# A change to a kernel

A Trainium2 kernel in Tile. Each change is traced through the code before it is run; then its result is given, and at the end why.

## The inputs

From the reference program:

~~~python
D_MODEL = 1024
BATCH = 1
SEQ = 2048
DEPTH = 1
D_MIX = D_MODEL
D_A = D_MIX // 2
D_B = D_MIX - D_A
CHUNK = 128
H_A = 4
HD_A = D_A // H_A
H_B = 4
HD_B = D_B // H_B
CONV_W = 31
D_FF = 4 * D_MODEL
IN_COLS = 2 * D_A + 2 * D_B
EPS = 1e-6
kernel_name = "hybrid_sgu_conformer_conv_block"
_drawn_inputs = setup_inputs
def setup_inputs(seed: int = 0) -> dict:
    key = jax.random.key(seed)
    ks = jax.random.split(key, 20)
    f32 = jnp.float32
    nrm = lambda k, shape, scale: jax.random.normal(k, shape, f32) * scale
    return {
        "x": jax.random.normal(ks[0], (BATCH, SEQ, D_MODEL), f32),
        "norm1_g": 1.0 + nrm(ks[1], (DEPTH, D_MODEL), 0.05),
        "w_in": nrm(ks[2], (DEPTH, D_MODEL, IN_COLS), D_MODEL ** -0.5),
        "sgu_ln_g": 1.0 + nrm(ks[3], (DEPTH, D_A), 0.05),
        "sgu_ln_b": nrm(ks[4], (DEPTH, D_A), 0.02),
        "sgu_w": nrm(ks[5], (DEPTH, H_A, CHUNK, CHUNK), CHUNK ** -0.5),
        "sgu_b": 1.0 + nrm(ks[6], (DEPTH, H_A, CHUNK), 0.1),
        "conv_w": nrm(ks[7], (DEPTH, CONV_W, D_B), CONV_W ** -0.5),
        "conv_b": nrm(ks[8], (DEPTH, D_B), 0.02),
        "conv_ln_g": 1.0 + nrm(ks[9], (DEPTH, D_B), 0.05),
        "conv_ln_b": nrm(ks[10], (DEPTH, D_B), 0.02),
        "w_out": nrm(ks[11], (DEPTH, D_MIX, D_MODEL), D_MIX ** -0.5),
        "norm2_g": 1.0 + nrm(ks[12], (DEPTH, D_MODEL), 0.05),
        "w_ff1": nrm(ks[13], (DEPTH, D_MODEL, D_FF), D_MODEL ** -0.5),
        "w_ff2": nrm(ks[14], (DEPTH, D_FF, D_MODEL), D_FF ** -0.5),
        "final_g": 1.0 + nrm(ks[15], (D_MODEL,), 0.05),
    }
def setup_inputs(seed=0):
    import zlib
    import numpy as np
    out = dict(_drawn_inputs(seed))
    spreads = {}
    factors = {'sgu_ln_g': 4.247,
     'sgu_ln_b': 24.792,
     'conv_b': 4.045,
     'conv_ln_b': 7.055,
     'conv_ln_g': 3.636,
     'sgu_b': 2.922}
    for name, (base, spread) in spreads.items():
        noise = np.random.default_rng([zlib.crc32(name.encode()), seed]).standard_normal(out[name].shape)
        drawn = base * np.exp(spread * noise) if base else spread * noise
        out[name] = __import__('jax').numpy.asarray(drawn.astype(out[name].dtype))
    for name, factor in factors.items():
        out[name] = (out[name] * factor).astype(out[name].dtype)
    return out
~~~

## The kernel

This version passes the check below.

~~~python
from contextlib import ExitStack
from itertools import chain
import concourse.bass as bass
import concourse.tile as tile
from concourse import mybir
from concourse.masks import make_identity
from concourse._compat import with_exitstack
F32 = mybir.dt.float32
F32R = mybir.dt.float32r
BF16 = mybir.dt.bfloat16
AF = mybir.ActivationFunctionType
ALU = mybir.AluOpType
P = 128
D = 1024
S = 2048
NB = 4
TB = 512
KD = D // P
NF = 32
TAPS = 31
HALO = TAPS - 1
EPS = 1e-6
V_G1, V_G2, V_LNG, V_LNB, V_CB, V_CG, V_CBE = 0, 8, 16, 20, 24, 28, 32
V_FG = 36
V_CW = 44
NV = V_CW + 4 * TAPS
SLOTS = 42
G_SLOTS = 8
T_SLOTS = 11
AHEAD = 3
W_AHEAD = 6
LAG = 1.5
SLACK = 2.0
ORDER = (1, 5, 6, 2, 7, 3, 4)
ORDER2 = (1, 2, 5, 6, 7, 3, 4)
class Clock:
    def __init__(self):
        self.time = 0.0
class Clocked:
    def __init__(self, engine, cost, clock=None):
        self.engine, self.cost, self.clock = engine, cost, clock or Clock()
    @property
    def time(self):
        return self.clock.time
    @time.setter
    def time(self, t):
        self.clock.time = t
    def __getattr__(self, name):
        op = getattr(self.engine, name)
        def call(out, *args, **kwargs):
            n = 1
            for d in out.shape[1:]:
                n *= d
            self.time += self.cost(n)
            return op(out, *args, **kwargs)
        return call
@with_exitstack
def hybrid_block_kernel(
    ctx: ExitStack,
    tc: tile.TileContext,
    x: bass.AP,
    xt: bass.AP,
    w_ct: bass.AP,
    w_v: bass.AP,
    w_o: bass.AP,
    w_1: bass.AP,
    w_2: bass.AP,
    sgu_wt: bass.AP,
    sgu_b: bass.AP,
    vecs: bass.AP,
    out: bass.AP,
):
    nc = tc.nc
    dve = Clocked(nc.vector, lambda n: 0.12 + n / 960.0)
    dsb = Clocked(nc.vector, lambda n: 0.15 + n / 640.0, dve.clock)
    gps = Clocked(nc.gpsimd, lambda n: 0.1 + n / 410.0)
    pe = Clocked(nc.tensor, lambda n: n / 2400.0)
    pe4 = Clocked(nc.tensor, lambda n: n / 1200.0, pe.clock)
    const = ctx.enter_context(tc.tile_pool(name="const", bufs=1))
    small = ctx.enter_context(tc.tile_pool(name="small", bufs=4))
    dram = ctx.enter_context(tc.tile_pool(name="dram", bufs=1, space=bass.MemoryType.DRAM))
    def pool(stack, name, bufs, psum=False):
        return stack.enter_context(tc.tile_pool(
            name=name, bufs=bufs, reuse_waits="tile",
            space=bass.MemoryType.PSUM if psum else bass.MemoryType.SB))
    slots = pool(ctx, "slots", SLOTS)
    gpool = pool(ctx, "gpool", G_SLOTS)
    t2 = pool(ctx, "t2", T_SLOTS)
    wsum = pool(ctx, "wsum", 4)
    banks = {}
    early = ctx.enter_context(ExitStack())
    banks["mm"] = pool(early, "ps_mm", 5, True)
    banks["cv"] = pool(early, "ps_cv", 1, True)
    banks["tp"] = pool(early, "ps_tp", 2, True)
    p_d = dram.tile([2, 4, P, 2, TB], F32, name="p_d")
    x1_d = dram.tile([NB, 4, P, 1024], F32, name="x1_d")
    f_d = [dram.tile([8, 4, P, 2, TB], F32, name=f"f_d{i}") for i in range(2)]
    w2_d = dram.tile([8, 7, 2, P, 2, 512], F32, name="w2_d")
    def slot(name, dtype=F32):
        return slots.tile([P, 1024], dtype, tag="s", name=name)
    def slot2(name):
        return slots.tile([P, 2, 512], F32R, tag="s", name=name)
    def tmp(name, dtype=F32):
        return t2.tile([P, 512], dtype, tag="tmp", name=name)
    def bank(kind, name):
        return banks[kind].tile([P, 512], F32, tag=kind, name=name)
    def mm_tile(name):
        return bank("mm", name)
    def tp_tile(name):
        return bank("tp", name)
    def tiny(name, n=4):
        return small.tile([P, n], F32, tag=f"{name}{n}", name=name)
    def act_pair(name):
        return slot(f"{name}_hi", F32R), slot(f"{name}_lo", F32R)
    def split(src, hi, lo):
        nc.scalar.copy(hi, src)
        n = src.shape[1]
        for e in (gps, dsb):
            e.time = max(e.time, pe.time - 3.0)
        e = gps if gps.time < max(pe.time + 5.0, dsb.time - 2.0) else dsb
        e.tensor_tensor(lo, src, hi.bitcast(F32), op=ALU.subtract)
    def split2(src, name):
        o = slot2(name)
        split(src, o[:, 0, :], o[:, 1, :])
        return o
    def halves(pair):
        return [(pair[0][:, a * 512:a * 512 + 512], pair[1][:, a * 512:a * 512 + 512])
                for a in range(2)]
    def mm3(ps, lhs, rhs, start, stop):
        (lh, ll), (rh, rl) = lhs, rhs
        for n, (a, b) in enumerate(((lh, rh), (lh, rl), (ll, rh))):
            pe.matmul(ps, a, b, start=start and n == 0, stop=stop and n == 2,
                      skip_group_check=True)
    def blk(hl, k):
        sl = slice(k * P, k * P + P)
        return hl[0][:, sl], hl[1][:, sl]
    def col_ap(c):
        return w_ct[c].rearrange("p k c -> p (k c)")
    stage_weights = {
        "g": [col_ap(c) for j in range(4) for c in (12 + j, 8 + j)],
        "v": [w_v[kp].rearrange("p a c -> p (a c)") for kp in range(4)]
        + [col_ap(j) for j in range(4)],
        "o": [w_o[n, a] for n in range(4) for a in range(2)],
    }
    stream = [ap for stage in "vgvgvgovgooo" for ap in stage_weights[stage]]
    raws, loaded = [], []
    taken = [0]
    def load_w(n):
        while len(raws) < min(n, len(stream)):
            raw = slot("raw")
            nc.sync.dma_start(raw, stream[len(raws)])
            raws.append(raw)
    def prefetch(n):
        while len(loaded) < min(n, len(stream)):
            load_w(len(loaded) + 1)
            hi, lo = act_pair("w")
            split(raws[len(loaded)], hi, lo)
            loaded.append((hi, lo))
            load_w(len(loaded) + 1)
    def next_w(ahead=AHEAD):
        prefetch(taken[0] + 1 + ahead)
        taken[0] += 1
        return loaded[taken[0] - 1]
    vec = const.tile([P, NV], F32, name="vec")
    nc.sync.dma_start(vec, vecs)
    ident = const.tile([P, P], F32, name="ident")
    make_identity(nc, ident)
    ones = const.tile([P, P], F32, name="ones")
    nc.vector.memset(ones, 1.0)
    nhalf = const.tile([P, 1], F32, name="nhalf")
    nc.vector.memset(nhalf, -0.5)
    wt = const.tile([P, 4, P], F32, name="wt")
    cbias = const.tile([P, 4, P], F32, name="cbias")
    def v(off, j):
        return vec[:, off + j:off + j + 1]
    def rsqrt(dst, src, mul):
        n = dst.shape[1]
        ve = tiny("ve")
        dve.tensor_scalar(ve[:, :n], src, mul, EPS, op0=ALU.mult, op1=ALU.add)
        nc.gpsimd.tensor_tensor(dst, ve[:, :n], nhalf.to_broadcast([P, n]), op=ALU.pow)
    def centre(mv, rs):
        rsqrt(rs, mv[:, :, 1], 1.0)
        nb = tiny("nb")
        dve.scalar_tensor_tensor(nb, mv[:, :, 0], -1.0, rs, op0=ALU.mult, op1=ALU.mult)
        return nb
    waiting, chains, tails = [], [], []
    def conv_chain(j, g, dst):
        acc = bank("cv", "acc")
        c = None
        for k in range(TAPS):
            cw = V_CW + j * TAPS + k
            w = vec[:, cw:cw + 1]
            if k == 0:
                dve.tensor_scalar(acc, g[:, 0:TB], w, v(V_CB, j), op0=ALU.mult, op1=ALU.add)
            else:
                if k == TAPS - 1:
                    c = tmp("c")
                dve.scalar_tensor_tensor(
                    acc if c is None else c, g[:, k:k + TB], w, acc, op0=ALU.mult, op1=ALU.add)
            yield
        tails.append([dve.time + LAG, conv_tail(j, c, dst)])
    def conv_tail(j, c, dst):
        pt = tp_tile("ct")
        st = small.tile([P, 4, 6], F32, tag="st", name="st")
        mv = small.tile([P, 4, 2], F32, tag="mv", name="mv")
        rs = tiny("rs")
        for i in range(4):
            pe4.transpose(pt[:, i * P:(i + 1) * P], c[:, i * P:(i + 1) * P], ident)
        for i in range(4):
            dve.bn_stats(st[:, i, :], pt[:, i * P:(i + 1) * P])
        for i in range(4):
            dve.bn_aggr(mv[:, i, :], st[:, i, :])
        nb = centre(mv, rs)
        yield dve.time + 2 * LAG
        for i in range(4):
            nc.scalar.activation(
                c[:, i * P:(i + 1) * P], pt[:, i * P:(i + 1) * P], AF.Identity,
                scale=rs[:, i:i + 1], bias=nb[:, i:i + 1])
        yield dve.time + LAG
        pb = tp_tile("cb")
        for i in range(4):
            pe4.transpose(pb[:, i * P:(i + 1) * P], c[:, i * P:(i + 1) * P], ident)
        y = dst.place(4 + j, "y")
        nc.scalar.activation(y, pb, AF.Silu, scale=v(V_CG, j), bias=v(V_CBE, j))
        dst.done(4 + j)
        yield None
    def background():
        for t in list(tails):
            if pe.time >= t[0]:
                t[0] = next(t[1])
                if t[0] is None:
                    tails.remove(t)
        while dve.time < pe.time - SLACK:
            while len(chains) < 1 and waiting:
                chains.append(waiting.pop(0))
            if not chains:
                dve.time = max(dve.time, pe.time - SLACK)
                return
            ch = chains.pop(0)
            if next(ch, 0) != 0:
                chains.append(ch)
    class Parts:
        def __init__(self, b):
            self.b, self.at, self.pairs, self.ready = b, [None] * KD, [None] * 4, set()
        def claim(self, *pairs):
            for p in pairs:
                if self.pairs[p] is None:
                    self.pairs[p] = slot("part")
                    for a in range(2):
                        self.at[2 * p + a] = self.pairs[p][:, a * 512:a * 512 + 512]
        def place(self, k, name):
            if self.b < 2:
                self.claim(k // 2)
            else:
                self.at[k] = tmp(name)
            return self.at[k]
        def done(self, k):
            self.ready.add(k)
            if self.b >= 2:
                nc.sync.dma_start(p_d[self.b - 2, k // 2, :, k % 2, :], self.at[k])
        def reload(self):
            for p in range(4):
                self.claim(p)
                nc.sync.dma_start(
                    self.pairs[p].rearrange("p (a t) -> p a t", a=2), p_d[self.b - 2, p])
                yield
    h = [[] for _ in range(NB)]
    parts = [Parts(b) for b in range(NB)]
    mix = [[] for _ in range(NB)]
    xr = [[] for _ in range(NB)]
    acc = [[] for _ in range(NB)]
    xt1 = [[] for _ in range(NB)]
    r2 = [const.tile([P, 4], F32, name=f"r2_{b}") for b in range(NB)]
    queue = []
    def tick(n=2):
        while n and queue:
            if next(queue[0], 0) == 0:
                queue.pop(0)
            else:
                n -= 1
        background()
    def drain():
        while queue:
            if next(queue[0], 0) == 0:
                queue.pop(0)
            elif waiting or chains or tails:
                pe.time += 0.1
                background()
    def norm1(b, r):
        ss = tiny("ss")
        xin = []
        def load(i):
            xin.append(slot("xin"))
            nc.sync.dma_start(xin[i], x[(4 * b + i) * P:(4 * b + i + 1) * P, :])
        load(0)
        for i in range(4):
            if i < 3:
                load(i + 1)
            yield
            junk = t2.tile([P, 1024], BF16, tag="tmp", name="junk")
            nc.scalar.activation(junk, xin[i], AF.Square, accum_out=ss[:, i:i + 1])
        rsqrt(r, ss, 1.0 / D)
    def spread(r, ps):
        dg = tmp("dg")
        n = r.shape[1]
        dsb.tensor_tensor(
            dg.rearrange("p (n t) -> p n t", t=P)[:, :n, :],
            ident.unsqueeze(1).to_broadcast([P, n, P]),
            r.unsqueeze(2).to_broadcast([P, n, P]), op=ALU.mult)
        yield
        pe4.matmul(ps, ones, dg[:, :n * P], start=True, stop=True)
    def make_h(b, h):
        r = tiny("r1")
        yield from norm1(b, r)
        yield
        ps = tp_tile("rbc")
        yield from spread(r, ps)
        hf = []
        def load(k):
            hf.append(tmp("hf"))
            nc.sync.dma_start(hf[k], xt[b, k // 2, :, k % 2, :])
        load(0)
        for k in range(KD):
            if k < KD - 1:
                load(k + 1)
            yield
            if k % 2 == 0:
                pair = halves(act_pair("h"))
            dve.scalar_tensor_tensor(
                hf[k], hf[k], v(V_G1, k), ps, op0=ALU.mult, op1=ALU.mult)
            split(hf[k], *pair[k % 2])
            h.append(pair[k % 2])
    def split_mix(src, mix):
        pair = None
        for k in range(KD):
            if k % 2 == 0:
                pair = halves(act_pair("m"))
            while k not in src.ready:
                yield
            split(src.at[k], *pair[k % 2])
            mix.append(pair[k % 2])
            yield
    def load_resid(b, kp):
        t = slot("xr")
        tc.keep_in_program_order(
            nc.sync.dma_start(t, xt[b, kp].rearrange("p a t -> p (a t)")))
        xt1[b].append(t)
        xr[b] += [t[:, 0:512], t[:, 512:1024]]
    def load_resids(b):
        for kp in range(4):
            load_resid(b, kp)
            yield
    def square_add(acc, src, last=False):
        sq = tmp("sq")[:, :src.shape[1]]
        nc.scalar.activation(sq, src, AF.Square)
        if not acc or last:
            acc.append(sq)
        else:
            gps.tensor_tensor(acc[0], acc[0], sq, op=ALU.add)
    def feature_sums(acc, n):
        pc = tp_tile("ssum")
        for i in range(n):
            for k, sq in enumerate(acc):
                pe4.matmul(pc[:, i:i + 1], sq[:, i * P:(i + 1) * P], ones[:, 0:1],
                           start=k == 0, stop=k == len(acc) - 1)
        return pc[:, :n]
    def token_rms(acc, r):
        yield
        rsqrt(r, feature_sums(acc, r.shape[1]), 1.0 / D)
    def columns(h, name):
        w = next_w()
        ps = mm_tile(name)
        for k in range(KD):
            mm3(ps, blk(w, k), h[k], k == 0, k == KD - 1)
        return ps
    halo = [None] * 4
    def stage_g(b, h, dst, late, r_rows=None):
        if b < 2:
            dst.claim(2, 3)
        for j in range(4):
            pg = columns(h, "pg")
            sg = tmp("sg")
            if r_rows is None:
                nc.scalar.activation(sg, pg, AF.Sigmoid)
            else:
                dve.tensor_tensor(sg, pg, r_rows, op=ALU.mult)
                nc.scalar.activation(sg, sg, AF.Sigmoid)
                nc.gpsimd.tensor_tensor(sg, sg, r_rows, op=ALU.mult)
            if late:
                late.pop()()
            tick()
            pv = columns(h, "pv")
            g = gpool.tile([P, HALO + TB], F32, tag="g", name="g")
            if b == 0:
                nc.gpsimd.memset(g[:, :HALO], 0.0)
            else:
                nc.gpsimd.tensor_copy(g[:, :HALO], halo[j])
            dve.tensor_tensor(g[:, HALO:], pv, sg, op=ALU.mult)
            if b < NB - 1:
                halo[j] = small.tile([P, HALO], F32, tag="halo", name="halo", bufs=5)
                nc.gpsimd.tensor_copy(halo[j], g[:, TB:])
            waiting.append(conv_chain(j, g, dst))
            tick()
    def stage_v(b, h, dst, r=None):
        ps = [mm_tile("pvv") for _ in range(4)]
        for kp in range(4):
            w = halves(next_w())
            for i in range(4):
                for a in range(2):
                    k = 2 * kp + a
                    mm3(ps[i], blk(h[k], i), w[a], k == 0, k == KD - 1)
            tick()
        mv = small.tile([P, 4, 2], F32, tag="mv", name="vmv")
        rs = tiny("rs")
        gv = []
        for i in range(4):
            gv.append(tmp("gv"))
            nc.scalar.activation(
                gv[i], ps[i], AF.Gelu, scale=1.0 if r is None else r[:, i:i + 1])
            st = small.tile([P, 6], F32, tag="vst", name="vst")
            dve.bn_stats(st, gv[i])
            dve.bn_aggr(mv[:, i, :], st)
        nb = centre(mv, rs)
        r_rows = None
        if r is not None:
            pr = tp_tile("rbc")
            for _ in spread(r, pr):
                pass
            r_rows = slot("r_rows")[:, :512]
            dve.tensor_copy(r_rows, pr)
        def gate(j, u):
            pm = tp_tile("sgu")
            for i in range(4):
                pe4.matmul(
                    pm[:, i * P:(i + 1) * P], gv[i][:, j * P:(j + 1) * P], wt[:, j, :],
                    start=True, stop=True)
            pm3 = pm.rearrange("p (c t) -> p c t", t=P)
            dve.scalar_tensor_tensor(
                pm3, pm3, v(V_LNG, j), cbias[:, j:j + 1, :].to_broadcast([P, 4, P]),
                op0=ALU.mult, op1=ALU.add)
            dve.tensor_tensor(u, pm, u, op=ALU.mult)
            dst.done(j)
        late = []
        for j in range(4):
            pu = columns(h, "pu")
            u = dst.place(j, "u")
            if r_rows is not None:
                dve.tensor_tensor(u, pu, r_rows, op=ALU.mult)
            nc.scalar.activation(u, pu if r_rows is None else u, AF.Gelu)
            if j == 0:
                for i in range(4):
                    nc.scalar.activation(
                        gv[i], gv[i], AF.Identity, scale=rs[:, i:i + 1], bias=nb[:, i:i + 1])
            else:
                gate(*late.pop())
            late.append((j, u))
            tick()
        return [lambda: gate(*late.pop())], r_rows
    def stage_o(b, n=1):
        for d in range(KD):
            w, ps = next_w(1), mm_tile("po")
            for k in range(KD):
                while len(mix[b]) <= k:
                    pe.time += 0.1
                    tick()
                mm3(ps, blk(w, (0, 4, 1, 5, 2, 6, 3, 7)[k]), mix[b][k], k == 0, k == KD - 1)
                if k == 3:
                    tick(n)
            dve.tensor_tensor(xr[b][d], ps, xr[b][d], op=ALU.add)
            square_add(acc[b], xr[b][d], d == KD - 1)
            if d % 2:
                nc.sync.dma_start(x1_d[b, d // 2], xt1[b][d // 2])
            tick(n)
        queue.append(token_rms(acc[b], r2[b]))
    xk = []
    for kp in range(4):
        load_w(min(kp + 1, 2))
        xk.append(slot("xk"))
        nc.sync.dma_start(xk[kp], xt[0, kp].rearrange("p a t -> p (a t)"))
    r0 = tiny("r1")
    stats = norm1(0, r0)
    next(stats)
    nc.sync.dma_start(wt, sgu_wt.rearrange("h s t -> s h t"))
    nc.sync.dma_start(cbias, sgu_b.unsqueeze(0).to_broadcast([P, 4, P]))
    nc.gpsimd.affine_select(
        out=wt, in_=wt, pattern=[[0, 4], [1, P]], compare_op=ALU.is_ge, fill=0.0,
        base=0, channel_multiplier=-1)
    for kp in range(4):
        prefetch(kp + 1)
        for a, hl in enumerate(halves(act_pair("h"))):
            xa = xk[kp][:, a * 512:a * 512 + 512]
            g1 = v(V_G1, 2 * kp + a)
            nc.scalar.activation(hl[0], xa, AF.Copy, scale=g1)
            dve.scalar_tensor_tensor(
                hl[1], xa, g1, hl[0].bitcast(F32), op0=ALU.mult, op1=ALU.subtract)
            h[0].append(hl)
    queue.append(stats)
    def make_cbias():
        for j in range(4):
            ps = tp_tile("rowsum")
            pe4.matmul(ps[:, :P], ones, wt[:, j, :], start=True, stop=True)
            dve.scalar_tensor_tensor(
                cbias[:, j, :], ps[:, :P], v(V_LNB, j), cbias[:, j, :], op0=ALU.mult, op1=ALU.add)
            yield
    queue.append(make_cbias())
    late, r_rows = stage_v(0, h[0], parts[0], r0)
    queue.append(make_h(1, h[1]))
    stage_g(0, h[0], parts[0], late, r_rows)
    drain()
    late, _ = stage_v(1, h[1], parts[1])
    queue.append(make_h(2, h[2]))
    stage_g(1, h[1], parts[1], late)
    drain()
    late, _ = stage_v(2, h[2], parts[2])
    queue.append(split_mix(parts[0], mix[0]))
    queue.append(load_resids(0))
    stage_g(2, h[2], parts[2], late)
    drain()
    queue.append(make_h(3, h[3]))
    stage_o(0)
    drain()
    late, _ = stage_v(3, h[3], parts[3])
    queue.append(split_mix(parts[1], mix[1]))
    queue.append(load_resids(1))
    stage_g(3, h[3], parts[3], late)
    drain()
    BANK = {1: ("y", True), 2: ("x", True), 5: ("z", True), 6: ("y", False), 7: ("y", False),
            3: ("z", False), 4: ("y", False)}
    INTO = {1: (0, 0), 2: (0, 0), 5: (1, 1), 6: (0, 1), 7: (1, 1), 3: (0, 1), 4: (1, 0)}
    class Stream:
        def __init__(self, gen):
            self.gen, self.made, self.ops = gen, 0, {}
        def upto(self, n):
            while self.made < n:
                item = next(self.gen, None)
                self.made += 1
                if item is not None:
                    self.ops[item[0]] = item[1]
        def get(self, key):
            while key not in self.ops:
                self.upto(self.made + 1)
            return self.ops.pop(key)
    def order_of(units):
        return ORDER if len(units) == 1 else ORDER2
    def left(src, units, tag):
        raw, s1 = {}, {}
        for i in order_of(units):
            for m in units:
                if i == 1:
                    raw[m] = [slot("wraw"), slot("wraw")]
                    for a in range(2):
                        nc.sync.dma_start(raw[m][a], src[m, a])
                (r11, r12), (r21, r22) = [(t[:, :512], t[:, 512:]) for t in raw[m]]
                if i == 5:
                    s1[m] = wsum.tile([P, 512], F32, tag="ws", name="ws")
                    dsb.tensor_tensor(s1[m], r21, r22, op=ALU.add)
                elif i == 6:
                    dsb.tensor_tensor(s1[m], s1[m], r11, op=ALU.subtract)
                elif i == 7:
                    dsb.tensor_tensor(r21, r11, r21, op=ALU.subtract)
                elif i == 3:
                    dsb.tensor_tensor(r12, r12, s1[m], op=ALU.subtract)
                s = {1: r11, 2: r12, 3: r12, 4: r22, 7: r21}.get(i)
                if s is None:
                    s = s1[m]
                yield (tag, m, i), split2(s, f"{tag}o")
    def right(b, i, j):
        (b11, b12), (b21, b22) = b
        def sub(out, x, y):
            dsb.tensor_tensor(out, x, y, op=ALU.subtract)
        if i == 5:
            sub(b11, b12, b11)
        elif i == 6:
            sub(b11, b22, b11)
        elif i == 7:
            sub(b12, b22, b12)
        elif i == 4:
            sub(b11, b21, b11)
        return {1: b11, 2: b21, 5: b11, 6: b11, 7: b12, 3: b22, 4: b11}[i]
    def product(i, m, bks, w, rhs):
        kind, first = BANK[i]
        if first:
            bks[m, kind] = mm_tile("p" + kind)
        ps = bks[m, kind]
        for j in range(4):
            mm3(ps, [w[:, n, j * P:(j + 1) * P] for n in range(2)],
                [rhs[j][:, n, :] for n in range(2)], first and j == 0, j == 3)
        return ps
    def multiply(tag, groups, rhs, out, after):
        bks = {}
        for g, units in enumerate(groups):
            for s, i in enumerate(order_of(units)):
                for m in units:
                    used[0] += 1
                    while None in rhs[i]:
                        tick(1)
                    w = wst.get((tag, m, i))
                    wst.upto(used[0] + W_AHEAD)
                    out(m, i, product(i, m, bks, w, rhs[i]))
                    beside()
                after(g == len(groups) - 1, s, i)
    UNITS = [[0, 1], *([m] for m in range(2, 14)), [14, 15]]
    used = [0]
    wst = Stream(chain(*[left(w_1, u, "u0") for u in UNITS], *[left(w_1, u, "u1") for u in UNITS]))
    def store_w2():
        for m in range(16):
            for key, o in left(w_2, [m], "w2"):
                nc.sync.dma_start(w2_d[m // 2, key[2] - 1, m % 2], o.bitcast(F32))
                yield (m, key[2]), True
    w2st = Stream(store_w2())
    pace = {"w2": 0.0, "done": 0.0}
    spare = []
    def beside(n=1):
        pace["done"] += pace["w2"]
        w2st.upto(min(int(pace["done"]), 112))
        for _ in range(n):
            if spare and next(spare[0], 0) == 0:
                spare.pop(0)
        tick(1)
    def quarter(tiles):
        return [[t[:, a * 512:a * 512 + 512] for t in tiles] for a in range(2)]
    def scale_rows(x, k, r):
        dve.scalar_tensor_tensor(x, x, v(V_G2, k), r, op0=ALU.mult, op1=ALU.mult)
    hops = [{i: [None] * 4 for i in ORDER} for _ in range(2)]
    def first_factors(pair):
        b, hop = 2 * pair, hops[pair]
        ps = tp_tile("rbc2")
        yield from spread(r2[b], ps)
        for j in range(4):
            for i in (1, 2):
                scale_rows(xr[b][2 * j + i - 1], 2 * j + i - 1, ps)
                hop[i][j] = split2(xr[b][2 * j + i - 1], "hop")
                yield
    def other_factors(pair):
        b, hop, b4 = 2 * pair, hops[pair], []
        ps = tp_tile("rbc2")
        yield from spread(r2[b + 1], ps)
        for j in range(4):
            b4.append([[xr[b + t][2 * j + a] for t in range(2)] for a in range(2)])
            scale_rows(xr[b + 1][2 * j], 2 * j, ps)
            hop[5][j] = split2(right(b4[j], 5, j), "hop")
            yield
        for i in ORDER2[3:]:
            for j in range(4):
                if i == 6:
                    scale_rows(xr[b + 1][2 * j + 1], 2 * j + 1, ps)
                hop[i][j] = split2(right(b4[j], i, j), "hop")
                yield
    queue.append(first_factors(0))
    stage_o(1)
    queue.append(other_factors(0))
    def up_out(pair):
        kept = {}
        def out(m, i, ps):
            blk_ = INTO[i]
            if i in (1, 5, 6):
                kept[m, blk_] = tmp("c")
                nc.scalar.copy(kept[m, blk_], ps)
                return
            if i == 4:
                c = tmp("c")
                nc.scalar.activation(c, ps, AF.Relu)
            else:
                c = kept.pop((m, blk_))
                dve.tensor_tensor(c, ps, c, op=ALU.add)
                nc.scalar.activation(c, c, AF.Relu)
            nc.scalar.activation(c, c, AF.Square)
            nc.sync.dma_start(f_d[pair][m // 2, 2 * blk_[0] + blk_[1], :, m % 2, :], c)
        return out
    def reopen_banks(phase, **count):
        early.close()
        st = ctx.enter_context(ExitStack())
        for kind, n in count.items():
            banks[kind] = pool(st, f"ps_{kind}_{phase}", n, True)
        return st
    def after_up0(last, s, i):
        pace["w2"] = 0.0 if last or queue else 0.45
        if waiting or chains:
            dve.time -= 0.4
        if last:
            if s == 0:
                queue.extend([parts[2].reload(), split_mix(parts[2], mix[2]), load_resids(2)])
            tick(2)
    multiply("u0", UNITS, hops[0], up_out(0), after_up0)
    queue.extend([parts[3].reload(), split_mix(parts[3], mix[3]), load_resids(3)])
    pace["w2"] = 0.4
    stage_o(2)
    queue.append(first_factors(1))
    stage_o(3)
    queue.append(other_factors(1))
    dn = {"x": [[] for _ in range(NB)]}
    def load_x1(b, kp):
        x = slot("x1")
        nc.sync.dma_start(x, x1_d[b, kp])
        dn["x"][b] += [x[:, 0:512], x[:, 512:1024]]
    DOWN = (1, 5, 6, 3, 7, 2, 4)
    STEPS = ([(1, j) for j in range(4)] + [(5, j) for j in range(3)] + [(6, j) for j in range(4)]
             + [(3, j) for j in range(3)] + [(5, 3)] + [(7, j) for j in range(4)] + [(3, 3)]
             + [(2, j) for j in range(4)] + [(4, j) for j in range(4)])
    LAST = {(0, 0): 2, (1, 1): 7, (0, 1): 3, (1, 0): 4}
    def f_ops(pair, n, ops, w2):
        fr = {}
        for i in (0, 1, 3, 2):
            fr[i] = slot("fraw")
            nc.sync.dma_start(fr[i], f_d[pair][n, i].rearrange("p m t -> p (m t)"))
        b = [[fr[0], fr[1]], [fr[2], fr[3]]]
        for i in DOWN:
            w2[i] = []
            for m in range(2):
                if pair == 0:
                    w2st.get((2 * n + m, i))
                w2[i].append(slot2("w2o"))
                nc.sync.dma_start(w2[i][m].bitcast(F32), w2_d[n, i - 1, m])
            ops[i] = act_pair("fo")
            split(right(b, i, 0), *ops[i])
            yield
    fops, w2s = [{} for _ in range(16)], [{} for _ in range(16)]
    gens = chain(*[f_ops(n // 8, n % 8, fops[n], w2s[n]) for n in range(16)])
    def finish(b, acc):
        for _ in range(4):
            yield
        r = tiny("r1")
        rsqrt(r, feature_sums(acc, 4), 1.0 / D)
        yield
        ps = tp_tile("rbc3")
        yield from spread(r, ps)
        x = dn["x"][b]
        for k in range(KD):
            yield
            dve.scalar_tensor_tensor(x[k], x[k], v(V_FG, k), ps, op0=ALU.mult, op1=ALU.mult)
            if k % 2:
                for a in range(2):
                    nc.sync.dma_start(out[b, k // 2, :, a, :], x[k - 1 + a])
    def down_chunk(pair, n, after):
        ops, w2 = fops[8 * pair + n], w2s[8 * pair + n]
        bks = {}
        accs = down_accs[pair]
        done = [0, 0]
        for i, j in STEPS:
            bank_, first = BANK[i]
            a, t = INTO[i]
            if first:
                bks[bank_, j] = mm_tile("py")
            ps = bks[bank_, j]
            for m in range(2):
                hl = [o[:, m * 512:m * 512 + 512] for o in ops[i]]
                mm3(ps, [w2[i][m][:, k, j * P:(j + 1) * P] for k in range(2)], hl,
                    first and m == 0, m == 1)
            x = dn["x"][2 * pair + t][2 * j + a]
            dve.tensor_tensor(x, ps, x, op=ALU.add)
            if n == 7 and LAST[a, t] == i:
                done[t] += 1
                square_add(accs[t], x, done[t] == 8)
                if done[t] == 8:
                    queue.append(finish(2 * pair + t, accs[t]))
            if j == 3:
                after(n, i)
                beside(2)
            elif j == 1:
                beside(0)
            else:
                tick(1)
    down_accs = [[[], []], [[], []]]
    def after_up1(last, s, i):
        pace["w2"] = 0.0 if queue else 0.7
        if last and s >= 1:
            for n in range(2 * s - 2, 2 * s):
                if n < 8:
                    load_x1(n % 2, n // 2)
            if s >= 4:
                next(gens)
    multiply("u1", UNITS, hops[1], up_out(1), after_up1)
    reopen_banks("d", mm=7, tp=1)
    pace["w2"] = 0.0
    def after_down(pair):
        def after(n, i):
            next(gens, 0)
            if n == 7 and pair == 0:
                for k in range(8):
                    if k * 7 // 8 == DOWN.index(i):
                        load_x1(2 + k % 2, k // 2)
        return after
    for pair in range(2):
        for n in range(8):
            down_chunk(pair, n, after_down(pair))
    drain()
_INS = ["x", "xt", "w_ct", "w_v", "w_o", "w_1", "w_2", "sgu_wt", "sgu_b", "vecs"]
def kernel(x, norm1_g, w_in, sgu_ln_g, sgu_ln_b, sgu_w, sgu_b, conv_w, conv_b,
           conv_ln_g, conv_ln_b, w_out, norm2_g, w_ff1, w_ff2, final_g):
    import numpy as np
    import concourse.bacc as bacc
    from concourse.bass_utils import run_bass_kernel_spmd
    def c(a):
        return np.ascontiguousarray(a)
    xs = np.asarray(x)[0]
    wi, wo = np.asarray(w_in)[0], np.asarray(w_out)[0]
    w1, w2 = np.asarray(w_ff1)[0], np.asarray(w_ff2)[0]
    def cols(a):
        return np.asarray(a)[0].reshape(-1, P).T
    cw = np.asarray(conv_w)[0].reshape(TAPS, 4, P).transpose(2, 1, 0).reshape(P, 4 * TAPS)
    arrays = {
        "x": c(xs),
        "xt": c(xs.reshape(NB, TB, 4, 2, P).transpose(0, 2, 4, 3, 1)),
        "w_ct": c(wi.reshape(KD, P, 16, P).transpose(2, 1, 0, 3)),
        "w_v": c(wi[:, 512:1024].reshape(4, 2, P, 512).transpose(0, 2, 1, 3)),
        "w_o": c(wo.reshape(4, 2, P, 4, 2, P).transpose(3, 4, 2, 1, 0, 5).reshape(4, 2, P, 1024)),
        "w_1": c(w1.reshape(4, 2, P, 16, 2, P).transpose(3, 4, 2, 1, 0, 5).reshape(16, 2, P, 1024)),
        "w_2": c(w2.reshape(16, 2, P, 4, 2, P).transpose(0, 4, 2, 1, 3, 5).reshape(16, 2, P, 1024)),
        "sgu_wt": c(np.asarray(sgu_w)[0].transpose(0, 2, 1)),
        "sgu_b": c(np.asarray(sgu_b)[0]),
        "vecs": c(np.concatenate(
            [cols(a) for a in (norm1_g, norm2_g, sgu_ln_g, sgu_ln_b, conv_b, conv_ln_g, conv_ln_b)]
            + [np.asarray(final_g).reshape(-1, P).T, cw], axis=1)),
    }
    nc = bacc.Bacc("TRN2", target_bir_lowering=False, num_devices=1,
                   dynamic_dma_scratch_size=1024)
    args, ins = [], {}
    for name in _INS:
        a = arrays[name]
        ins[f"in_{name}"] = a
        args.append(nc.dram_tensor(f"in_{name}", a.shape, mybir.dt.from_np(a.dtype), kind="ExternalInput").ap())
    o = nc.dram_tensor("out_0", (NB, 4, P, 2, TB), F32, kind="ExternalOutput").ap()
    with tile.TileContext(nc, schedule_with_timeline_sim=True) as tc:
        hybrid_block_kernel(tc, *args, o)
    r = run_bass_kernel_spmd(nc, [ins], core_ids=[0])
    y = r.results[0]["out_0"].transpose(0, 4, 1, 3, 2)
    return c(y).reshape(1, S, D)
~~~

## The check

Each version is built for the chip and then run in the instruction-level simulator with its race detector on. The run must end, and the outputs must be finite and agree with the reference within bounds. A version can fail by a data race, a semaphore race, a deadlock, NaN or inf, wrong values, a read of memory that it has not written, or a refusal by the build. The simulator fills memory that was never written with NaN and refuses most reads of bytes that still belong to an earlier tile. Tile gives a tile its slot at its first write; tiles of one tag take their slots in the order in which the code first writes them, while other ready work may be reordered; a deadlock over slots is found when the kernel is built.

## Change 1, to the kernel above

~~~diff
--- before.py
+++ after.py
@@ -26,9 +26,8 @@
 NV = V_CW + 4 * TAPS
 SLOTS = 42
 G_SLOTS = 8
-T_SLOTS = 11
+T_SLOTS = 10
 AHEAD = 3
-W_AHEAD = 6
 LAG = 1.5
 SLACK = 2.0
 ORDER = (1, 5, 6, 2, 7, 3, 4)
@@ -86,7 +85,7 @@
     slots = pool(ctx, "slots", SLOTS)
     gpool = pool(ctx, "gpool", G_SLOTS)
     t2 = pool(ctx, "t2", T_SLOTS)
-    wsum = pool(ctx, "wsum", 4)
+    wsum = pool(ctx, "wsum", 5)
     banks = {}
     early = ctx.enter_context(ExitStack())
     banks["mm"] = pool(early, "ps_mm", 5, True)
@@ -114,6 +113,8 @@
         return slot(f"{name}_hi", F32R), slot(f"{name}_lo", F32R)
     def split(src, hi, lo):
         nc.scalar.copy(hi, src)
+        rest(src, hi, lo)
+    def rest(src, hi, lo):
         n = src.shape[1]
         for e in (gps, dsb):
             e.time = max(e.time, pe.time - 3.0)
@@ -279,8 +280,8 @@
             else:
                 n -= 1
         background()
-    def drain():
-        while queue:
+    def drain(left=0):
+        while len(queue) > left:
             if next(queue[0], 0) == 0:
                 queue.pop(0)
             elif waiting or chains or tails:
@@ -342,8 +343,7 @@
             yield
     def load_resid(b, kp):
         t = slot("xr")
-        tc.keep_in_program_order(
-            nc.sync.dma_start(t, xt[b, kp].rearrange("p a t -> p (a t)")))
+        nc.sync.dma_start(t, xt[b, kp].rearrange("p a t -> p (a t)"))
         xt1[b].append(t)
         xr[b] += [t[:, 0:512], t[:, 512:1024]]
     def load_resids(b):
@@ -527,43 +527,69 @@
     BANK = {1: ("y", True), 2: ("x", True), 5: ("z", True), 6: ("y", False), 7: ("y", False),
             3: ("z", False), 4: ("y", False)}
     INTO = {1: (0, 0), 2: (0, 0), 5: (1, 1), 6: (0, 1), 7: (1, 1), 3: (0, 1), 4: (1, 0)}
-    class Stream:
-        def __init__(self, gen):
-            self.gen, self.made, self.ops = gen, 0, {}
+    class Pipe:
+        def __init__(self, items, name, post=None):
+            self.items, self.name, self.post = list(items), name, post
+            self.at, self.src, self.ops = [0] * 5, {}, {}
+        def run(self, *upto):
+            for s, n in zip(range(4, -1, -1), upto):
+                while self.at[s] < min(n, len(self.items)):
+                    self.one(s)
+        def one(self, s):
+            if s and self.at[s - 1] <= self.at[s]:
+                self.one(s - 1)
+            self.step(s, self.at[s])
+            self.at[s] += 1
+        def step(self, s, n):
+            key, load, make = self.items[n]
+            if s == 0:
+                load()
+            elif s == 1:
+                self.src[key] = make()
+            elif s == 2:
+                self.ops[key] = slot2(self.name)
+                nc.scalar.copy(self.ops[key][:, 0, :], self.src[key])
+            elif s == 3:
+                o = self.ops[key]
+                rest(self.src.pop(key), o[:, 0, :], o[:, 1, :])
+            elif self.post:
+                self.post(key, self.ops.pop(key))
         def upto(self, n):
-            while self.made < n:
-                item = next(self.gen, None)
-                self.made += 1
-                if item is not None:
-                    self.ops[item[0]] = item[1]
+            for s in range(5):
+                while self.at[s] < min(n, len(self.items)):
+                    self.one(s)
         def get(self, key):
-            while key not in self.ops:
-                self.upto(self.made + 1)
-            return self.ops.pop(key)
+            n = next(n for n in range(len(self.items)) if self.items[n][0] == key)
+            self.upto(n + 1)
+            return self.ops.pop(key, None)
     def order_of(units):
         return ORDER if len(units) == 1 else ORDER2
     def left(src, units, tag):
-        raw, s1 = {}, {}
+        raw, sums = {}, {}
+        def loader(m):
+            def load():
+                raw[m] = [slot("wraw"), slot("wraw")]
+                for a in range(2):
+                    nc.sync.dma_start(raw[m][a], src[m, a])
+            return load
+        def maker(m, i):
+            def make():
+                (r11, r12), (r21, r22) = [(t[:, :512], t[:, 512:]) for t in raw[m]]
+                if i in (5, 6):
+                    sums[m, i] = wsum.tile([P, 512], F32, tag="ws", name="ws")
+                out, x, y, op = {
+                    5: (sums.get((m, 5)), r21, r22, ALU.add),
+                    6: (sums.get((m, 6)), sums.get((m, 5)), r11, ALU.subtract),
+                    7: (r21, r11, r21, ALU.subtract),
+                    3: (sums.get((m, 5)), r12, sums.get((m, 6)), ALU.subtract)}.get(i, [None] * 4)
+                if out is None:
+                    return {1: r11, 2: r12, 4: r22}[i]
+                dsb.tensor_tensor(out, x, y, op=op)
+                return out
+            return make
         for i in order_of(units):
             for m in units:
-                if i == 1:
-                    raw[m] = [slot("wraw"), slot("wraw")]
-                    for a in range(2):
-                        nc.sync.dma_start(raw[m][a], src[m, a])
-                (r11, r12), (r21, r22) = [(t[:, :512], t[:, 512:]) for t in raw[m]]
-                if i == 5:
-                    s1[m] = wsum.tile([P, 512], F32, tag="ws", name="ws")
-                    dsb.tensor_tensor(s1[m], r21, r22, op=ALU.add)
-                elif i == 6:
-                    dsb.tensor_tensor(s1[m], s1[m], r11, op=ALU.subtract)
-                elif i == 7:
-                    dsb.tensor_tensor(r21, r11, r21, op=ALU.subtract)
-                elif i == 3:
-                    dsb.tensor_tensor(r12, r12, s1[m], op=ALU.subtract)
-                s = {1: r11, 2: r12, 3: r12, 4: r22, 7: r21}.get(i)
-                if s is None:
-                    s = s1[m]
-                yield (tag, m, i), split2(s, f"{tag}o")
+                yield (tag, m, i), loader(m) if i == 1 else lambda: None, maker(m, i)
     def right(b, i, j):
         (b11, b12), (b21, b22) = b
         def sub(out, x, y):
@@ -586,37 +612,61 @@
             mm3(ps, [w[:, n, j * P:(j + 1) * P] for n in range(2)],
                 [rhs[j][:, n, :] for n in range(2)], first and j == 0, j == 3)
         return ps
-    def multiply(tag, groups, rhs, out, after):
-        bks = {}
-        for g, units in enumerate(groups):
-            for s, i in enumerate(order_of(units)):
-                for m in units:
-                    used[0] += 1
-                    while None in rhs[i]:
-                        tick(1)
-                    w = wst.get((tag, m, i))
-                    wst.upto(used[0] + W_AHEAD)
-                    out(m, i, product(i, m, bks, w, rhs[i]))
-                    beside()
-                after(g == len(groups) - 1, s, i)
+    due = []
+    def later(n, f):
+        due.append([n, f])
+    def step():
+        now = []
+        for d in due:
+            d[0] -= 1
+            if d[0] <= 0:
+                now.append(d)
+        for d in now:
+            due.remove(d)
+            d[1]()
+    def multiply(tag, groups, pair, out, after):
+        bks, rhs, more = {}, hops[pair], hop_pipe[pair]
+        n = 0
+        with tc.manual_schedule():
+            for g, units in enumerate(groups):
+                for s, i in enumerate(order_of(units)):
+                    for m in units:
+                        if n >= 4 and more.at[3] < 20:
+                            more.upto(4 * (ORDER2.index(i) - 1))
+                        w = wst.get((tag, m, i))
+                        out(m, i, product(i, m, bks, w, rhs[i]))
+                        used[0] += 1
+                        step()
+                        u = used[0]
+                        wst.run(u, u + 4, u + 5, u + 6, u + 9)
+                        if n < 2:
+                            drain(1 - n)
+                        elif n < 14:
+                            k = 2 * (n - 2)
+                            more.run(k, k, k, k + 2, k + 2)
+                        n += 1
+                        beside()
+                    after(g == len(groups) - 1, s, i)
+            while due:
+                step()
     UNITS = [[0, 1], *([m] for m in range(2, 14)), [14, 15]]
     used = [0]
-    wst = Stream(chain(*[left(w_1, u, "u0") for u in UNITS], *[left(w_1, u, "u1") for u in UNITS]))
-    def store_w2():
-        for m in range(16):
-            for key, o in left(w_2, [m], "w2"):
-                nc.sync.dma_start(w2_d[m // 2, key[2] - 1, m % 2], o.bitcast(F32))
-                yield (m, key[2]), True
-    w2st = Stream(store_w2())
+    wst = Pipe(chain(*[left(w_1, u, "u0") for u in UNITS], *[left(w_1, u, "u1") for u in UNITS]), "w1o")
+    def store_w2(key, o):
+        nc.sync.dma_start(w2_d[key[1] // 2, key[2] - 1, key[1] % 2], o.bitcast(F32))
+    w2st = Pipe(chain(*[left(w_2, [m], "w2") for m in range(16)]), "w2p", store_w2)
     pace = {"w2": 0.0, "done": 0.0}
-    spare = []
     def beside(n=1):
-        pace["done"] += pace["w2"]
-        w2st.upto(min(int(pace["done"]), 112))
-        for _ in range(n):
-            if spare and next(spare[0], 0) == 0:
-                spare.pop(0)
-        tick(1)
+        if pace["w2"]:
+            pace["done"] += pace["w2"]
+            k = int(pace["done"])
+            w2st.run(k - 1, k, k + 1, k + 2, k + 4)
+        tick(n)
+    def prefill():
+        u = used[0]
+        for n in range(u + 1, u + 5):
+            wst.run(u, n, n + 1, n + 2, n + 5)
+            yield
     def quarter(tiles):
         return [[t[:, a * 512:a * 512 + 512] for t in tiles] for a in range(2)]
     def scale_rows(x, k, r):
@@ -631,24 +681,31 @@
                 scale_rows(xr[b][2 * j + i - 1], 2 * j + i - 1, ps)
                 hop[i][j] = split2(xr[b][2 * j + i - 1], "hop")
                 yield
-    def other_factors(pair):
-        b, hop, b4 = 2 * pair, hops[pair], []
-        ps = tp_tile("rbc2")
-        yield from spread(r2[b + 1], ps)
-        for j in range(4):
-            b4.append([[xr[b + t][2 * j + a] for t in range(2)] for a in range(2)])
-            scale_rows(xr[b + 1][2 * j], 2 * j, ps)
-            hop[5][j] = split2(right(b4[j], 5, j), "hop")
-            yield
-        for i in ORDER2[3:]:
+    row_scale = [None, None]
+    def other_scale(pair):
+        row_scale[pair] = tp_tile("rbc2")
+        yield from spread(r2[2 * pair + 1], row_scale[pair])
+    def other_items(pair):
+        b = 2 * pair
+        def maker(i, j):
+            def make():
+                b4 = [[xr[b + t][2 * j + a] for t in range(2)] for a in range(2)]
+                if i in (5, 6):
+                    scale_rows(b4[i - 5][1], 2 * j + i - 5, row_scale[pair])
+                return right(b4, i, j)
+            return make
+        for i in ORDER2[2:]:
             for j in range(4):
-                if i == 6:
-                    scale_rows(xr[b + 1][2 * j + 1], 2 * j + 1, ps)
-                hop[i][j] = split2(right(b4[j], i, j), "hop")
-                yield
+                yield (i, j), lambda: None, maker(i, j)
+    def put_hop(pair):
+        def put(key, o):
+            hops[pair][key[0]][key[1]] = o
+        return put
+    hop_pipe = [Pipe(other_items(pair), "hop", put_hop(pair)) for pair in range(2)]
     queue.append(first_factors(0))
+    queue.append(prefill())
     stage_o(1)
-    queue.append(other_factors(0))
+    queue.append(other_scale(0))
     def up_out(pair):
         kept = {}
         def out(m, i, ps):
@@ -663,9 +720,15 @@
             else:
                 c = kept.pop((m, blk_))
                 dve.tensor_tensor(c, ps, c, op=ALU.add)
-                nc.scalar.activation(c, c, AF.Relu)
-            nc.scalar.activation(c, c, AF.Square)
-            nc.sync.dma_start(f_d[pair][m // 2, 2 * blk_[0] + blk_[1], :, m % 2, :], c)
+            def square():
+                if i != 4:
+                    nc.scalar.activation(c, c, AF.Relu)
+                nc.scalar.activation(c, c, AF.Square)
+            def store():
+                nc.sync.dma_start(
+                    f_d[pair][m // 2, 2 * blk_[0] + blk_[1], :, m % 2, :], c)
+            later(1, square)
+            later(2, store)
         return out
     def reopen_banks(phase, **count):
         early.close()
@@ -681,13 +744,16 @@
             if s == 0:
                 queue.extend([parts[2].reload(), split_mix(parts[2], mix[2]), load_resids(2)])
             tick(2)
-    multiply("u0", UNITS, hops[0], up_out(0), after_up0)
+    dve.cost, dsb.cost = (lambda n: 0.18 + n / 960.0), (lambda n: 0.15 + n / 512.0)
+    pe.cost = lambda n: 0.0135 + n / 2400.0
+    multiply("u0", UNITS, 0, up_out(0), after_up0)
     queue.extend([parts[3].reload(), split_mix(parts[3], mix[3]), load_resids(3)])
     pace["w2"] = 0.4
     stage_o(2)
     queue.append(first_factors(1))
+    queue.append(prefill())
     stage_o(3)
-    queue.append(other_factors(1))
+    queue.append(other_scale(1))
     dn = {"x": [[] for _ in range(NB)]}
     def load_x1(b, kp):
         x = slot("x1")
@@ -708,7 +774,7 @@
             w2[i] = []
             for m in range(2):
                 if pair == 0:
-                    w2st.get((2 * n + m, i))
+                    w2st.get(("w2", 2 * n + m, i))
                 w2[i].append(slot2("w2o"))
                 nc.sync.dma_start(w2[i][m].bitcast(F32), w2_d[n, i - 1, m])
             ops[i] = act_pair("fo")
@@ -769,7 +835,7 @@
                     load_x1(n % 2, n // 2)
             if s >= 4:
                 next(gens)
-    multiply("u1", UNITS, hops[1], up_out(1), after_up1)
+    multiply("u1", UNITS, 1, up_out(1), after_up1)
     reopen_banks("d", mm=7, tp=1)
     pace["w2"] = 0.0
     def after_down(pair):
~~~

### Trace

1. Hunks in order.
 - `T_SLOTS` 11 → 10, `W_AHEAD` gone, and `wsum` (tag "ws") 4 → 5 slots.
 - `split` is cut into a scalar copy plus `rest`, and `drain` gains `left`.
 - `load_resid` loses its program-order pin.
 - `Stream` becomes the five-stage `Pipe`: 0 load, 1 make, 2 slot2 and copy, 3 `rest`, 4 post.
 - `left` now yields items and holds two "ws" tiles per unit, `sums[m,5]` and `sums[m,6]`.
 - `multiply` runs inside `tc.manual_schedule()`, with `due`/`later`/`step`.
 - `wst`, `w2st` and `hop_pipe` are Pipes, `beside` drives `w2st.run`, and `prefill` is new.
 - `other_factors` becomes `other_scale` plus items.
 - `up_out` defers square and store, the cost models change, and the `w2st.get` key gains "w2".

2. Names. `W_AHEAD` and `spare` have no reader left. `drain(left=0)` shadows the function `left` only inside itself. The `hops` and `hop_pipe` globals of the function are set before the first `multiply` call. The keys agree: `left(w_2, [m], "w2")` yields ("w2", m, i), `f_ops` asks for ("w2", 2n+m, i), and `store_w2` uses `key[1]` and `key[2]`. These close.

3. Values in `left`. Item 5 gives S5 = r21+r22 and item 6 gives S6 = S5−r11. Item 7 overwrites r21 with r11−r21 after item 5 has read it. Item 3 writes r12−S6 into S5. Is a source overwritten before its `rest`? S5 is rewritten by make 3, which stands 4 items after item 5 in `ORDER` and 6 after in the paired order. The make stage leads `rest` by two items (u+6 against u+4), so item 5's `rest` comes first. r12 is no longer modified. The values hold.

4. Hop pipe. `right` rewrites b11 at items 5 and 6 for the same j, 4 items apart, and `more.run(k, k, k, k + 2, k + 2)` keeps make at most 2 ahead of `rest`. For i=5, `more.upto(4*(2-1))` forces the four operands before the product from n=4 on. This closes without a stale operand.

5. Deferred stores. Closures keep c, m and i of their own call. `later(1, square)` is executed by the `step()` just after `out`, and the store comes one step later. `while due: step()` flushes them before `multiply` ends. The ordering of relu, square and DMA is kept in program order.

6. Now tag "ws". The old code held one tile per unit: 2 for a pair plus 1 for w2, in 4 slots. The new code holds two per unit. `sums[m,5]` lives from make 5 to the `rest` of item 3, and `sums[m,6]` lives from make 6 until make 3 has read it. A paired unit therefore holds 4 and a w2 unit 2, which is 6 against 5 slots. Do the two ever coincide?

7. Indices of w1. Group [0,1] is items 0–13, the twelve single units are 14–97, and [14,15] begins at 98. With ORDER2: item 1 at 98, 99; item 2 at 100, 101; item 5 at 102, 103; item 6 at 104, 105; item 7 at 106, 107; item 3 at 108, 109. `wst.run(u, u + 4, u + 5, u + 6, u + 9)` zips with stages 4, 3, 2, 1, 0, so make reaches u+6 items. S5 of 14 is made at u=97, S5 of 15 at u=98, S6 of 14 at u=99 and S6 of 15 at u=100. Make 3 for m=14 (index 108) would come at u=103.

8. Progress of w2 in the first `multiply`. `pace["w2"]` is 0.0 at first. n=0 calls `drain(1)` and n=1 calls `drain(0)`, so the queue is empty when `after_up0` follows the pair of s=0 and sets 0.45. Nothing refills the queue until the last group's s==0. So after `beside` of product n, done = 0.45·(n−1).
 - First trip, n=2: 0.45, k=0.
 - Middle, n=50: 22.05, k=22.
 - n=96: 42.75, k=42, make count 44.
 - n=97: 43.2, k=43, so `w2st.run(42, 43, 44, 45, 47)`.
 - n=98: 43.65, k still 43.

9. State of w2 at k=43. Items 42, 43 and 44 are unit 6's items 1, 5 and 6. Make count 45 means S5 and S6 of unit 6 are both made. `rest` count 43 covers only up to item 42. Item 3 of unit 6 is index 47. Both tiles are live, and their last readers lie later in the program.

10. At n=99, `used` becomes 100 and `wst.run` comes before `beside`. Live in "ws": w2 unit 6's S5 and S6, plus S5 of 14, S5 of 15 and S6 of 14. That is five. Make 105 then writes a sixth tile, S6 of 15. Older tiles, those of unit 13 included, have ended: unit 13's item 3 is index 96 and was rested at u=93. No slot is free, and none of the five ends before this write in program order.

11. Can reordering rescue it? Inside `manual_schedule` the printed intent is program order, though its body is not shown. Test the looser rule as well. A w2 slot is freed only after item 47's copy and `rest`, whose slot2 of tag "s" is first written after the slot2 of w1 item 105. That one is filled by a scalar copy of S6 of 15, the very tile lacking a slot. The tiles of 14 and 15 are no better. S5 of 14 and S5 of 15 end with items 108 and 109, and S6 of 14 ends with make 108, which comes later on the same Vector stream. First writes in tag order close the cycle for the S5 tiles on any schedule. For S6 of 14, make 108 reads only S6 and r12 and writes S5, so a free scheduler might hoist it. In-order issue under the manual schedule forbids that, since the blocked make 105 stands ahead of it.

12. The remaining places, briefly. The first group [0,1] does not meet this, because w2 has made nothing by then. `rbc2` now holds one of the two "tp" banks until hop item 7, as a long-lived row scale, while only one other tp tile is needed at a time in that span. `T_SLOTS` 10 carries kept c tiles and two deferred ones, with no overrun seen in a single unit.

13. Weighing. No wrong value or unwritten read was found in the pipes. The "ws" count comes to six live tiles in five slots at the 100th product of the first up-projection. It rests on fixed Python counters and not on timing. A slot wait that nothing earlier can satisfy is found when the kernel is built, ahead of any numeric result. The forecast is a deadlock over the `wsum` slots.

Verdict before the run: it deadlocks (chance of passing: 7 in 100).

### Result

The version deadlocked.

~~~text
DeadlockException: Deadlock detected!
Tile w1o_4570 (needed by I-4571, InstTensorCopy from kernel.py::551) is waiting for a slot of tag 's' of pool 'slots' (bufs=42); all of that tag's slots are held by hop_3850, hop_3869, hop_3892, hop_3917, hop_3939, hop_3964, hop_3988, hop_4014, hop_4327, hop_4330, hop_4337, hop_4339, hop_4395, hop_4398, hop_4405, hop_4407, hop_4451, hop_4454, hop_4459, hop_4461, hop_4509, hop_4512, hop_4515, hop_4517, raw_4177, w1o_4449, w1o_4481, w1o_4505, w1o_4538, w2p_4485, w2p_4546, w_hi_4173, w_lo_4174, wraw_4299, wraw_4391, wraw_4392, wraw_4549, wraw_4550, xr_2386, xr_2388, xr_2434, xr_2436.
If the tiles on a line above must be live at the same time, raise bufs= for their tag or give some of them another tag.
  line 889, in kernel: with tile.TileContext(nc, schedule_with_timeline_sim=True) as tc:
~~~

## Trying a fix

The message names tag "s", not "ws". `w1o_4570` is the copy at n=11. Its 42 slots hold 24 hops, 4 `xr`, 4 `w1o`, 2 `w2p`, 5 `wraw` and 3 stage_o weights. Under `manual_schedule` the slot-freeing `rest` calls follow that copy. The lookahead in `wst.run`, together with `w2st.run`, set this off. Even later, 28 hops and 3 weights leave 11 slots, while 5 `w1o`, up to 5 `wraw` of w1 at the last pair, 2 `w2p` and 3 `wraw` of w2 ask for more. No space is printed for more slots, so both lookaheads and `prefill` must shrink. Step 10's six "ws" tiles remain, and also stand at the second up-projection's first pair; writing item 3 into S6 ends S5 after item 5's `rest` and make 6.

~~~diff
--- before.py
+++ after.py
@@ -582,5 +582,5 @@
                     6: (sums.get((m, 6)), sums.get((m, 5)), r11, ALU.subtract),
                     7: (r21, r11, r21, ALU.subtract),
-                    3: (sums.get((m, 5)), r12, sums.get((m, 6)), ALU.subtract)}.get(i, [None] * 4)
+                    3: (sums.get((m, 6)), r12, sums.get((m, 6)), ALU.subtract)}.get(i, [None] * 4)
                 if out is None:
                     return {1: r11, 2: r12, 4: r22}[i]
@@ -639,5 +639,5 @@
                         step()
                         u = used[0]
-                        wst.run(u, u + 4, u + 5, u + 6, u + 9)
+                        wst.run(u, u + 1, u + 2, u + 3, u + 3)
                         if n < 2:
                             drain(1 - n)
@@ -661,9 +661,9 @@
             pace["done"] += pace["w2"]
             k = int(pace["done"])
-            w2st.run(k - 1, k, k + 1, k + 2, k + 4)
+            w2st.run(k - 1, k, k + 1, k + 2, k + 3)
         tick(n)
     def prefill():
         u = used[0]
-        for n in range(u + 1, u + 5):
+        for n in range(u + 1, u + 2):
             wst.run(u, n, n + 1, n + 2, n + 5)
             yield
~~~

Counted in program order, tag "s" now peaks at 41 of 42: at the starts of n=10 and n=12, and when single or paired w1 units meet a w2 unit change. Tag "ws" needs at most three for a pair and two for w2, which is five. Make still leads `rest` by two, so S6 is rested before item 3 overwrites it. The margin of one slot and the later stage_o and down phases are the risk; a pass is likelier than not. Chance of passing: 70 in 100.

The patched version produced NaN or inf.

~~~text
NonfiniteError: p_d_84 has 65536 nan elements, 50%
~~~

### A second try, on top of the first

The first fault is gone: the build ended without a deadlock, and one that it hid now shows. The 65536 NaN elements are P times TB, 50 % of one `p_d[self.b - 2, p]` of 131072, so `reload` read a pair of which only one half had been stored. `done` stores conv halves from `conv_tail`, which `background` advances only as the modelled clocks allow. The change raised the costs of `dve` and `dsb`, likely the trigger, so a chain or tail is still open when `reload` is called; which block's is not printed. Nothing orders `reload` after `done`. The repair here finishes `waiting`, `chains` and `tails` first. Doing that where block 2's reload is queued also covers block 3. Waiting inside `reload` could delay `load_resids` and `first_factors` past their readers.

~~~diff
--- before.py
+++ after.py
@@ -743,4 +743,7 @@
         if last:
             if s == 0:
+                while waiting or chains or tails:
+                    pe.time += 0.1
+                    background()
                 queue.extend([parts[2].reload(), split_mix(parts[2], mix[2]), load_resids(2)])
             tick(2)
~~~

All conv chains of blocks 2 and 3 are queued before the first up-projection, so the loop leaves every half stored in program order before either `reload`. Each pass adds 0.1 to the modelled time, so it ends. Conv work takes no slot of tag "s"; its "tmp" tiles and two "tp" banks have room after `other_scale` has been consumed. The remaining risk is a further fault in the second up-projection or the down phase, not reached numerically so far. Chance of passing: 77 in 100.

The patched version passed the check.

The run confirms that the build ends and the check passes; the patched version was not run on a chip. No run tested the `wsum` line or any shrunk window alone, so "must shrink" is unproven, as is the cost change as trigger. The patch cures both faults. It gives up prefetch depth and the spreading of leftover conv work over the rest of the last group. `Pipe.upto`, reached through `w2st.get`, still makes every operand before any `rest` if w2 lags.

## Why change 1 failed

A tile without a free slot waits, and a cycle of waits stops the build: the message and the stated check give this rule. Before the change `multiply` stood outside `manual_schedule`, where ready work may be reordered, which likely protected the pool.

The second fault has another rule: a read depends only on writes that the code has already issued, so an earlier `reload` finds unwritten DRAM, which the simulator fills with NaN.

On a chip. The build stops while the instructions are being ordered, so no program exists and nothing reaches a chip.

The trace in hindsight. The outcome was right but the cause was wrong: the trace blamed `wsum` at the 100th product, while the build stopped over tag "s" at n=11.

Steps 6 to 11 decided it. Their count of six "ws" tiles in five slots recounts correctly, but the build stopped long before that product. The patched version shortens S5's life, so no run tested that count.

False steps:
- Step 11: "A w2 slot is freed only after item 47's copy and `rest`". That holds for S5 of w2 unit 6. Its S6 is freed once item 44's `rest` and make 47 have read it, as step 6 says of such tiles.
- Step 12: "w2 has made nothing by then". `w2st` makes two items at n=2 and six by n=10, so its first S5 is live beside the pair's four tiles. The conclusion for "ws" holds: make 3 of m=0 ends one S6 before w2 makes its own, so at most five are live.
- Step 13: "over the `wsum` slots". The message names pool `slots`.

No step summed tag "s", although `u + 9` and `k + 4` are printed. No step asked whether the conv work ends before `reload`, although hunk by hunk the trace noted that "the cost models change". Step 11's reliance on the unseen body of `manual_schedule` stays open.

To carry over. When a change deepens look-ahead or starts a second prefetch stream in a pool that also holds long-lived operands, add up every live tile of that tag at each first write, above all while the last operands are being made. Do this before settling on a smaller pool's later overflow. Where modelled clocks pace the code, check also that each producer has been issued before its reader.
